# A change to a kernel

A Trainium2 kernel in raw Bass. Each change is traced through the code before it is run; then its result is given, and at the end why.

## The inputs

From the reference program:

~~~python
D_MODEL = 1024
BATCH = 1
SEQ = 512
DEPTH = 2
D_MIX = D_MODEL
W_CONV = D_MIX // 4
W_GLA = D_MIX // 4
W_MLA = D_MIX // 4
W_CFM = D_MIX // 4
SC_WIDTH = 3
GLA_HEADS = 4
GLA_DV = W_GLA // GLA_HEADS
GLA_DK = GLA_DV // 2
GLA_LOWRANK = 16
GLA_TAU = 16.0
GLA_CHUNK = 64
MLA_HEADS = 4
MLA_V_DIM = W_MLA // MLA_HEADS
MLA_NOPE = 64
MLA_ROPE = 32
MLA_Q_RANK = 256
MLA_KV_RANK = 128
ROPE_BASE = 10000.0
Q_BLOCK = 128
CFM_WIDTH = 31
D_FF = 2816
FFN_CONV_WIDTH = 3
DN_ALPHA = (2.0 * DEPTH) ** 0.25
DN_BETA = (8.0 * DEPTH) ** -0.25
EPS = 1e-5
SPLIT_SIZES = (
    W_CONV, W_CONV, W_CONV,
    GLA_HEADS * GLA_DK, GLA_HEADS * GLA_DK, W_GLA, W_GLA,
    GLA_LOWRANK, GLA_LOWRANK,
    MLA_Q_RANK, MLA_KV_RANK, MLA_ROPE,
    2 * W_CFM,
)
D_IN = sum(SPLIT_SIZES)
DEPTH_2 = 1
CTX_LEN = 256
GRID_W = 64
MIX_W = 2 * D_MODEL
SSD_HEADDIM = 64
SSD_W = 3 * MIX_W // 4
SSD_HEADS = SSD_W // SSD_HEADDIM
SSD_GROUPS = 4
SSD_HPG = SSD_HEADS // SSD_GROUPS
SSD_STATE = 128
def setup_inputs(seed=0):
    out = dict(first_inputs(seed))
    for name, value in second_inputs(seed + 1).items():
        if name != "x":
            out[name + "_2"] = value
    return out
def setup_inputs(seed=0):
    import zlib
    import numpy as np
    out = dict(_drawn_inputs(seed))
    spreads = {}
    factors = {'b_gla_a': 8.0,
     'g_gla_head': 6.704,
     'g_mla_q': 6.305,
     'g_mla_kv': 4.272,
     'g_cfm_ln': 5.17,
     'b_cfm_ln': 4.92,
     'g_branch': 3.417,
     'ctx_2': 7.158,
     'c_ctx_2': 8.0,
     'b_mod_2': 2.88,
     'norm1_w_2': 5.312,
     'norm2_w_2': 3.384,
     'conv_b_2': 21.996,
     'd_skip_2': 35.232,
     'ssd_norm_w_2': 6.205,
     'pool_scale_2': 2.799,
     'router_b_2': 6.975,
     'b1_2': 24.877,
     'b2_2': 64.0,
     'final_norm_w_2': 8.148}
    for name, (base, spread) in spreads.items():
        noise = np.random.default_rng([zlib.crc32(name.encode()), seed]).standard_normal(out[name].shape)
        drawn = base * np.exp(spread * noise) if base else spread * noise
        out[name] = jnp.asarray(drawn.astype(out[name].dtype))
    for name, factor in factors.items():
        out[name] = (out[name] * factor).astype(out[name].dtype)
    return out
~~~

## The kernel

This version passes the check below. Parts that the changes do not touch are left out, as marked.

~~~python
from contextlib import ExitStack
import numpy as np
import concourse.bass as bass
from concourse import mybir
P = 128
T = 512
TB = T // P
D = 1024
KD = D // P
DEPTH = 2
D_FF = 2816
KF = D_FF // P
# ... lines 13 to 35 left out
SSD_W = SSD_HEADS * HEAD_W
GW = HPG * HEAD_W
XC = SSD_W // P
# ... lines 39 to 49 left out
SWIGLU_ALPHA = 1.702
# ... lines 51 to 74 left out
CONST_COLS = [("ident", P), ("ones", P), ("ones_d", P), ("ones_mix", P), ("heads64", P), ("upto", P), ("after", P),
              ("inv_freq", 1), ("eps", 1), ("sin_sign", 1), ("eps2", 1), ("before", P), ("from", P), ("pool_share", len(POOL_WINDOWS) * GRID_W)]
# ... lines 77 to 100 left out
    def up(self, *names):
        self.n += 1
        for name in names:
            self.note(*name)
        return 1
# ... lines 106 to 109 left out
def build(nc, io, marks, found):
    with ExitStack() as ctx:
# ... lines 112 to 115 left out
        pe_done, act_done, dve_done = sem("pe_done"), sem("act_done"), sem("dve_done")
# ... lines 117 to 167 left out
        def const(name):
            a, n = CONST_AT[name]
            return consts[:, a:a + n]
# ... lines 171 to 248 left out
        probe = sb("probe", [P, 1])
# ... lines 250 to 277 left out
        def squares(width):
            if width == T:
                return sq[:]
            return hT[:, 0:KD * width // T, :].rearrange("p k t -> p (k t)").rearrange("p (k t) -> p k t", t=width)
# ... lines 282 to 341 left out
        def bank_of(*name):
            return banks[marks[("bank",) + name][1] if marks is not None else 0]
        @block.sync
        def _(sp):
# ... lines 346 to 386 left out
            sp.wait_ge(dve_done, when("normed", ("final",), KD - 1))
# ... lines 388 to 390 left out
        def _(pool):
# ... lines 392 to 401 left out
            pool.wait_ge(act_done, when("norm_out", ("ln2", DEPTH - 1), KD - 1))
# ... lines 403 to 419 left out
            for i in range(P // EXPERTS):
                r = slice(i * EXPERTS, (i + 1) * EXPERTS)
                nc.gpsimd.tensor_copy(idents[r, :], const("ident")[r, r]).then_inc(pool_done, did.up(("idents",)))
# ... lines 423 to 495 left out
        def _(pe):
# ... lines 497 to 552 left out
            def chunks(name, lhs, rhs, n, m=P, width=T, ready=None):
                out = bank(*name)
                for k in range(n):
                    if ready:
                        pe.wait_ge(*reached(*ready, k))
                    mm(out[0:m, 0:width], lhs(k), rhs(k), k == 0, k == n - 1, *(name if k == n - 1 else ()))
            def columns(name, w, rhs, m, width, ready):
                out, groups = bank(*name), P // m
                for k in range(KD):
                    pe.wait_ge(*reached(*ready, k))
                    o = k % groups * m
                    mm(out[o:o + m, 0:width], w[:, k, 0:m], rhs(k), k < groups, k >= KD - groups,
                       *(name if k == KD - 1 else ()))
            def norm(tag, src, at, n, ones, center=True, width=T):
                if center and tag[0] == "in":
                    out = bank("mean", tag)
                    for k in range(n):
                        pe.wait_ge(s_x[k // 2], 16)
                        mm(out[:], ones, src[:, k, :], k == 0, k == n - 1, *(("mean", tag) if k == n - 1 else ()))
                if center and tag[0] == "cfm":
                    pe.wait_ge(dve_done, when("norm_in", tag))
                    chunks(("mean", tag), lambda k: ones, lambda k: src[:, k, :], n)
                chunks(("var", tag), lambda k: ones, lambda k: squares(width)[:, at + k, :], n, width=width,
                       ready=("square", tag))
                if ("var", tag) in MOD_AT_SPOT:
                    modulation(MOD_AT_SPOT["var", tag])
# ... lines 579 to 600 left out
            ident, ones, ones_mix, ones_d = const("ident"), const("ones"), const("ones_mix"), const("ones_d")
            norm(("in",), xT, 0, KD, ones_d)
            for l in range(DEPTH):
                in_layer = state["stream"]
                project(l, "ckv", ready=("norm_out", ("in",) if l == 0 else ("ln2", l - 1)))
                for name in ("cq0", "cq1", "misc", "a0"):
                    project(l, name)
                norm(("kv", l), sq, 0, 1, ones, center=False)
# ... lines 609 to 615 left out
                pe.wait_ge(dve_done, when("normed", ("kv", l), 0))
# ... lines 617 to 680 left out
                def variance(tag, rows_of):
                    chunks(("var", tag), lambda k: ones_mix, lambda k: rows_of[:, k, :], 2, ready=("square", tag))
# ... lines 683 to 712 left out
                for c in range(2):
                    norm(("gla", l, c), sq, c, 1, const("heads64"), center=False)
# ... lines 715 to 727 left out
                for m in range(KD):
# ... lines 729 to 734 left out
                    if m > 0:
                        running("mean", ("ln1", l), xT, m - 1, ("norm_in", ("ln1", l)))
                running("mean", ("ln1", l), xT, KD - 1, ("norm_in", ("ln1", l)))
                norm(("ln1", l), xT, 0, KD, ones_d)
# ... lines 739 to 770 left out
                def up(t, c, v):
                    hi, lo = split_tile(t)
                    pe.wait_ge(dve_done, when("w_lo", l, t))
                    out = bank("up", l, c, v)
                    for k in range(KD):
                        three(out, hi, lo, h_hi, h_lo, k, k, k == 0, k == KD - 1,
                              *(("up", l, c, v) if k == KD - 1 else ()))
                    did.note("split_used", l, t)
                    used()
# ... lines 780 to 792 left out
                for t, (kind, a, b) in enumerate(FFN_SEQ):
# ... lines 794 to 801 left out
                    if kind == "down":
                        if a == FFN_PARTS - 1 and b > 0:
                            running("mean", ("ln2", l), xT, b - 1, ("norm_in", ("ln2", l)))
                        if l == DEPTH - 1 and (a, b) == (FFN_PARTS - 1, CTX_VAR):
                            norm(("ctx1",), None, 0, KD, ones_d, center=False, width=CTX)
                state["stream"] = first + 2 * KF + 3 * KD
                running("mean", ("ln2", l), xT, KD - 1, ("norm_in", ("ln2", l)))
                if l == DEPTH - 1:
                    state["job"] += 1
                norm(("ln2", l), xT, 0, KD, ones_d)
            assert state["mod"] == MOD_CHUNKS
            for k in range(KD):
                running("var", ("x1",), sq, k, ("square", ("x1",)))
# ... lines 815 to 823 left out
            columns(("dt_of", "x"), w, lambda k: xT[:, k, :], 64, T, ("norm_out", ("x1",)))
            columns(("dt_of", "c"), w, lambda k: hc[:, k, :], 64, CTX, ("norm_out", ("ctx1",)))
# ... lines 826 to 840 left out
            for c in range(XC + 2 * GROUPS):
# ... lines 842 to 847 left out
                if c < XC + GROUPS:
                    chunks(("chan", "c", c), lambda k: w[:, k, :], lambda k: hc[:, k, :], KD, width=CTX)
# ... lines 850 to 877 left out
            for b in range(NB):
                for d, tri in enumerate((const("upto"), const("from"))):
# ... lines 880 to 882 left out
            mm(bank("total")[:, 0:NB * DT_W], ones, la.rearrange("p b n -> p (b n)"), True, True, "total")
# ... lines 884 to 888 left out
            for s, (d, kind, b) in enumerate(SCAN):
                if kind == "c" and s in POOL_BEFORE:
                    pool_projection(POOL_BEFORE[s])
                if kind == "x":
# ... lines 893 to 900 left out
                    def segments(g):
                        pe.wait_ge(dve_done, when("seg_in", s, g))
                        for half in range(2):
                            mm(bank("seg", s, g, half)[:, 0:GW], const(("after", "before")[d]),
# ... lines 905 to 954 left out
            def out2_var(m):
                pe.wait_ge(*reached("square", ("x2",), m))
                mm(state["var"][:], ones_d, sq[:, m, :], m == 0, m == KD - 1, *((("var", ("x2",))) if m == KD - 1 else ()))
# ... lines 958 to 972 left out
            for half in range(2):
                outs = [bank_in(4 * half + j, "out2", 4 * half + j) for j in range(4)]
                for i, k in enumerate(MIXED_ORDER):
# ... lines 976 to 987 left out
                    if half == 1 and i == 4:
                        state["var"] = bank_in(0, "var", ("x2",))
# ... lines 990 to 1000 left out
            columns(("router",), w, lambda k: xT[:, k, :], EXPERTS, T, ("norm_out", ("x2",)))
# ... lines 1002 to 1020 left out
            for b in range(TB + 1):
                for c in range(min(b + 1, TB)):
                    mm(out[:, b * EXPERTS:(b + 1) * EXPERTS], const("before") if c == b else ones, chosen[:, c, :],
# ... lines 1024 to 1066 left out
            def expert_block(i, more):
                turn_did = Count("pe", found, ("moe" if more else "moe_last",))
                def bias(out, at):
# ... lines 1070 to 1085 left out
                                                  u_part[:, half, k * P:(k + 1) * P], ident)
                    ins.then_inc(moe_pe_done, turn_did.up(("act_t", half)))
                pe.wait_ge(moe_dve_done, in_turn(i, "xg_kept", 1, back=1))
                pe.wait_ge(moe_pool_done, in_turn(i, "sel", back=1))
                bias(banks[0:2], 0)
                for k in range(KD):
                    product(k, xg_hi, xg_lo, banks[0:2], k)
                if more:
                    pe.wait_ge(moe_pool_done, in_turn(i, "pick", back=1))
                    meta_of_slots().then_inc(moe_pe_done, turn_did.up(("meta",)))
                bias(banks[2:4], D)
                for k in range(KD):
                    product(KD + k, xg_hi, xg_lo, banks[2:4], k)
                    if k == 2:
                        act_turned(0)
                pe.wait_ge(moe_act_done, in_turn(i, "y_kept", 1, back=1))
                bias(banks[4:6], 2 * D).then_inc(moe_pe_done, turn_did.up(("y_bias",)))
                pe.wait_ge(moe_dve_done, in_turn(i, "act_lo", 0, more=more))
                for k in range(3):
                    product(2 * KD + k, act_hi, act_lo, banks[4:6], k)
                if more:
                    pe.wait_ge(moe_act_done, in_turn(i, "meta_kept", more=more))
                act_turned(1)
                if more:
                    pe.wait_ge(s_got, i * 16 + 16)
                    x_turned(0).then_inc(moe_pe_done, turn_did.up(("x_t", 0)))
                product(2 * KD + 3, act_hi, act_lo, banks[4:6], 3)
                if more:
                    x_turned(1).then_inc(moe_pe_done, turn_did.up(("x_t", 1)))
                pe.wait_ge(moe_dve_done, in_turn(i, "act_lo", 1, more=more))
                for k in range(4, KD):
                    product(2 * KD + k, act_hi, act_lo, banks[4:6], k)
                if more:
                    turn_did.close()
            last = blocks_but_last(pe)
            with pe.Fori(0, last) as i:
                expert_block(i, True)
            expert_block(last, False)
            pe.wait_ge(dve_done, when("last_rows"))
            state["job"] = 0
            for m in range(KD):
                out = bank("sums", m)
                if m % 4 == 0:
                    pe.wait_ge(moe_act_done, in_turn(last, "y_kept", m // 4, more=False))
                mm(out[:], y_slot[:, m * P:(m + 1) * P], last_rows, True, False)
                if m == 0:
                    pe.wait_ge(s_sum, 16 * TB)
                for b in range(TB):
                    mm(out[:, b * P:(b + 1) * P], h2[:, b, m * P:(m + 1) * P], ident, False, b == TB - 1,
                       *(("sums", m) if b == TB - 1 else ()))
                if m >= 2:
                    running("var", ("final",), sq, m - 2, ("square", ("final",)))
            for k in (KD - 2, KD - 1):
                running("var", ("final",), sq, k, ("square", ("final",)))
        @block.scalar
        def _(act):
            did = Count("act", found)
            norms = []
            def deviation(tag, eps="eps", width=T, scale=1.0, out=None):
                if out is None:
                    if len(norms) >= 2:
# ... lines 1147 to 1157 stand in the diff
                    act.wait_ge(dve_done, when("centred", tag, k))
                    nc.scalar.activation(sq[:, k, :], src[:, k, :], ACT.Square).then_inc(act_done, did.up(("square",
                        tag, k)))
                deviation(tag)
            def shifted(tag, src, dst, n, bcol, func=ACT.Identity):
                act.wait_ge(act_done, did.n)
                for k in range(n):
                    act.wait_ge(dve_done, when("normed", tag, k))
                    nc.scalar.activation(dst[:, k, :], src[:, k, :], func, bias=bcol(k)).then_inc(act_done,
                        did.up(("norm_out", tag, k)))
            act.wait_ge(s_const, 16)
            act.wait_ge(s_in, 16)
            nc.scalar.activation(csil[:], col2("cond", 0, 16), ACT.Silu).then_inc(act_done, did.up(("csil",)))
            layer_norm(("in",), xT, KD)
            shifted(("in",), xT, hT, KD, lambda k: col(None, "ln_in_b", k))
            act.wait_ge(dve_done, when("angles"))
            act.wait_ge(act_done, did.n)
            nc.scalar.activation(sin_t[64:128, :], sin_t[64:128, :], ACT.Sin).then_inc(act_done, did.up())
            act.wait_ge(act_done, did.n)
            nc.scalar.activation(cos_t[64:128, :], cos_t[64:128, :], ACT.Sin).then_inc(act_done, did.up(("sines",)))
            for l in range(DEPTH):
                def keep(name, func=ACT.Copy, **kw):
                    act.wait_ge(pe_done, when("full", "proj", l, name))
                    act.wait_ge(act_done, did.n)
                    nc.scalar.activation(proj[:, SLOT[name], :], bank_of("proj", l, name)[:], func,
                        **kw).then_inc(act_done, did.up(("free", "proj", l, name), ("proj", l, name)))
                for i, name in enumerate(("ckv", "cq0", "cq1")):
                    tag, k = (("kv", l), 0) if i == 0 else (("q", l), i - 1)
                    act.wait_ge(pe_done, when("full", "proj", l, name))
                    act.wait_ge(act_done, did.n)
                    nc.scalar.activation(sq[:, i, :], bank_of("proj", l, name)[:], ACT.Square).then_inc(act_done,
                        did.up(("square", tag, k)))
                    keep(name)
                keep("misc")
                keep("a0")
                deviation(("kv", l), scale=1.0 / P)
                deviation(("q", l))
                keep("a1"), keep("gate0", ACT.Sigmoid), keep("gate1", ACT.Sigmoid)
                for h in range(HEADS):
                    pair, o = h // 2, NOPE * (h % 2)
                    act.wait_ge(pe_done, when("full", "knope", l, pair))
                    act.wait_ge(act_done, did.n)
                    nc.scalar.activation(kc[0:NOPE, h, :], bank_of("knope", l, pair)[o:o + NOPE, :],
                        ACT.Copy).then_inc(act_done, did.up(("free", "knope", l, pair), ("key_nope", l, h)))
                for b in range(TB):
                    act.wait_ge(pe_done, when("full", "mv", l, b))
                    act.wait_ge(act_done, did.n)
                    nc.scalar.activation(vmla[:, b, :], bank_of("mv", l, b)[:, 0:MIX], ACT.Copy).then_inc(act_done,
                        did.up(("free", "mv", l, b), ("mv_kept", l, b)))
                def turned_out(i):
                    h, b = i // TB, i % TB
                    act.wait_ge(pe_done, when("full", "turn", l, i))
                    act.wait_ge(act_done, did.n)
                    nc.scalar.activation(probs_t[:, h % 2, :, b * P:(b + 1) * P], bank_of("turn", l,
                        i)[:].rearrange("p (s t) -> p s t", t=P), ACT.Copy).then_inc(act_done, did.up(("free",
                        "turn", l, i), ("turned", l, i)))
                def keep_latent(pair):
                    act.wait_ge(pe_done, when("full", "yc", l, pair))
                    act.wait_ge(act_done, did.n)
                    nc.scalar.activation(y[:, 4 + pair, :], bank_of("yc", l, pair)[:],
                        ACT.Copy).then_inc(act_done, did.up(("free", "yc", l, pair), ("yc", l, pair)))
                def keep_values(first):
# ... lines 1220 to 1224 left out
                keep("q", scale=DK ** -0.5)
                for i in range(HEADS * TB):
# ... lines 1227 to 1230 left out
                    nc.scalar.activation(probs[:, i % 2, :], bank_of("score", l, i)[:], ACT.Exp, bias=negmax[:,
# ... lines 1232 to 1239 left out
                    if i == DECAY_STEP + 1:
                        for d in range(2):
                            act.wait_ge(dve_done, when("la_abs", l, d))
                            nc.scalar.activation(e_la[:, d, :], e_la[:, d, :], ACT.Exp, scale=-1.0).then_inc(act_done,
                                did.up())
                        for d in range(2):
                            act.wait_ge(act_done, did.all_but(1))
                            nc.scalar.activation(e_la[:, d, :], e_la[:, d, :], ACT.Ln, bias=const("ones")[:,
# ... lines 1248 to 1255 left out
                for j in range(TB):
                    for d in range(2):
                        act.wait_ge(dve_done, when("kdec_arg", l, j, d))
                        nc.scalar.activation(kdec[:, d], kdec[:, d], ACT.Exp, scale=-1.0).then_inc(act_done,
                            did.up(("kdec_exp", l, j, d)))
                    for d in range(2):
                        if 0 < (TB - 1 - j, j)[d]:
# ... lines 1263 to 1267 left out
                            nc.scalar.activation(khat[:, d, j % 2, :], cpos[:, d, j * P:(j + 1) * P], ACT.Exp,
                                bias=cpos[:, d, a:a + 1], scale=-1.0).then_inc(act_done, did.up())
                            act.wait_ge(act_done, did.n)
                            nc.scalar.activation(qhat[:, d, j % 2, t0:t1], cpos[:, d, t0:t1], ACT.Exp, bias=cneg[:,
# ... lines 1272 to 1274 left out
                    if j == TB - 1:
                        for i, tag in enumerate((("cfm", l), ("branch", l, 0), ("branch", l, 2))):
                            deviation(tag, out=deviations[:, i, :])
# ... lines 1278 to 1309 left out
                act.wait_ge(pe_done, when("full", "var", ("branch", l, 0)))
                squared(("branch", l, 3), y[:, 6:8, :], early_squares[3])
                for c in range(2):
                    deviation(("gla", l, c))
                deviation(("branch", l, 3))
                act.wait_ge(dve_done, when("yb_gated", l))
                squared(("branch", l, 1), y[:, 2:4, :], sq[:, 2:4, :])
                deviation(("branch", l, 1))
                layer_norm(("ln1", l), xT, KD)
                def round_tile_ff(t):
                    n = when("split", l, t)
                    act.wait_ge(s_tile[n % RING], 16 * (n // RING + 1))
                    act.wait_ge(pe_done, when("split_used", l, t - NSPLIT) if t >= NSPLIT else when("full", "var", ("ln1", l)))
# ... lines 1323 to 1326 left out
                for k in range(KD):
                    act.wait_ge(dve_done, when("normed", ("ln1", l), k))
                    nc.scalar.activation(h_hi[:, k, :], xT[:, k, :], ACT.Identity, bias=col(l, "ln1_b", k)).then_inc(
                        act_done, did.up(("h_hi", l, k)))
                shifted(("ln1", l), xT, hT, KD, lambda k: col(l, "ln1_b", k))
# ... lines 1332 to 1349 left out
                for t, (kind, c, v) in enumerate(FFN_SEQ):
# ... lines 1351 to 1354 left out
                    if l == DEPTH - 1 and (kind, c) == ("down", FFN_PARTS - 1):
                        if v == CTX_VAR - 1:
                            act.wait_ge(s_ctx, 16)
                            act.wait_ge(dve_done, when("free", "down", l, 0, KD - 1))
                            for k in range(KD):
                                nc.scalar.activation(squares(CTX)[:, k, :], hc[:, k, :], ACT.Square).then_inc(act_done,
                                    did.up(("square", ("ctx1",), k)))
                        if v == CTX_VAR + 1:
                            deviation(("ctx1",), "eps2", CTX)
                        if v == CTX_VAR + 3:
                            shifted(("ctx1",), hc, hc, KD, lambda k: modv[:, k, 1:2])
# ... lines 1366 to 1379 left out
                layer_norm(("ln2", l), xT, KD)
                if l < DEPTH - 1:
                    shifted(("ln2", l), xT, hT, KD, lambda k: col(l, "ln2_b", k))
            for k in range(KD):
                act.wait_ge(dve_done, when("normed", ("ln2", DEPTH - 1), k))
                nc.scalar.activation(hT[:, k, :], xT[:, k, :], ACT.Identity, bias=col(DEPTH - 1, "ln2_b", k)).then_inc(
                    act_done, did.up(("norm_out", ("ln2", DEPTH - 1), k)))
                if k < KD // 2:
                    act.wait_ge(act_done, did.n)
                    nc.scalar.activation(sq[:, k, :], hT[:, k, :], ACT.Square).then_inc(act_done,
                        did.up(("square", ("x1",), k)))
# ... lines 1391 to 1398 left out
            deviation(("x1",), "eps2")
            shifted(("x1",), xT, xT, KD, lambda k: modv[:, k, 0:1])
            act.wait_ge(s_res, 16)
            for k in range(KD):
                act.wait_ge(act_done, when("norm_out", ("x1",), k))
                nc.scalar.activation(x_hi[:, k, :], xT[:, k, :], ACT.Copy).then_inc(act_done, did.up(("x_hi", k)))
            round_conv(1)
            for part, at, width in (("x", 0, T), ("c", T, CTX)):
                act.wait_ge(pe_done, when("full", "dt_of", part))
                act.wait_ge(act_done, did.n)
                nc.scalar.activation(dt_t[:, at:at + width], bank_of("dt_of", part)[:, 0:width],
                    ACT.Copy).then_inc(act_done, did.up(("free", "dt_of", part), ("dt_kept",)))
            def convolved_x(c):
# ... lines 1412 to 1414 left out
                nc.scalar.activation(dst, conv_x[:, c % 2], ACT.Silu, bias=col2("conv_b", c)).then_inc(act_done,
                    did.up(("conv_out", "x", c)))
            def convolved_c(c):
                act.wait_ge(dve_done, when("conv", "c", c))
                act.wait_ge(act_done, did.n)
                nc.scalar.activation(conv_c[:, c % 2], conv_c[:, c % 2], ACT.Silu, bias=col2("conv_b",
# ... lines 1421 to 1430 left out
            def keep_channels(kind, pad, width, c):
# ... lines 1432 to 1435 left out
                nc.scalar.activation(pad[:, c % 2, 2:width + 2], bank_of("chan", kind, c)[:, 0:width],
# ... lines 1437 to 1450 left out
            nc.scalar.activation(dt[:], dt[:], ACT.Exp, scale=-1.0).then_inc(act_done, did.up())
            act.wait_ge(act_done, did.n)
            nc.scalar.activation(dt[:], dt[:], ACT.Ln, bias=const("ones")[:, 0:1]).then_inc(act_done,
# ... lines 1454 to 1524 left out
            nc.scalar.activation(rs_tok[:], sumsq[:], ACT.Sqrt, bias=const("eps2"),
                scale=1.0 / SSD_W).then_inc(act_done, did.up(("tok_dev",)))
# ... lines 1527 to 1536 left out
            def round_mixed(i):
                k = MIXED_ORDER[i]
                name, scale = (("poolw", k - XC), col2("pool_scale", k - XC)) if k >= XC else (("yt", k),
                    col2("ssd_norm_w", k))
                act.wait_ge(pe_done, when("full", *name))
                nc.scalar.activation(mixed_hi[k], bank_of(*name)[:], ACT.Copy, scale=scale).then_inc(act_done,
                    did.up(("mixed_hi", k)))
            def square_out(k):
                act.wait_ge(dve_done, when("mixer_out", k))
                nc.scalar.activation(sq[:, k, :], hT[:, k, :], ACT.Square).then_inc(act_done, did.up(("square",
                    ("x2",), k)))
# ... lines 1548 to 1566 left out
            deviation(("x2",), "eps2")
            shifted(("x2",), xT, xT, KD, lambda k: modv[:, 3 * KD + k, 0:1])
# ... lines 1569 to 1586 left out
            act.wait_ge(dve_done, when("normed_all", ("x2",)))
# ... lines 1588 to 1598 left out
            def expert_block(i, more):
                turn_did = Count("act", found, ("moe" if more else "moe_last",))
                def gate_silu(half):
                    act.wait_ge(moe_dve_done, in_turn(i, "act", half, back=1))
                    act.wait_ge(s_freed, i * MOE_TILES + (half + 1) * KD)
                    nc.scalar.activation(silu[:, half, :], bank_pairs[half][:].rearrange("p (n two) -> p n two",
                        two=2)[:, :, 0], ACT.Silu, scale=SWIGLU_ALPHA).then_inc(moe_act_done, turn_did.up(("silu", half)))
                def round_act(half):
                    act.wait_ge(moe_pe_done, in_turn(i, "act_t", half, more=more))
                    nc.scalar.activation(act_hi[:, 4 * half:4 * half + 4, :], by_slot(6 + half), ACT.Copy,
                        scale=1.0 / SWIGLU_ALPHA).then_inc(moe_act_done, turn_did.up(("act_hi", half)))
                nc.scalar.activation(probe[0:1, :], const("ones")[0:1, 0:1], ACT.Silu).then_inc(moe_act_done,
                    turn_did.up())
                for t in range(SPLITS, KD + SPLITS - 1):
                    round_tile(i, t)
                gate_silu(0)
                if more:
                    act.wait_ge(moe_pe_done, in_turn(i, "meta", more=more))
                    nc.scalar.activation(meta, banks[7][:, 0:4], ACT.Copy).then_inc(moe_act_done,
                        turn_did.up(("meta_kept",)))
                for t in range(KD + SPLITS - 1, KD + SPLITS + 2):
                    round_tile(i, t)
                round_act(0)
                for t in range(KD + SPLITS + 2, 2 * KD + SPLITS - 1):
                    round_tile(i, t)
                gate_silu(1)
                for t in range(2 * KD + SPLITS - 1, MOE_TILES):
                    round_tile(i, t)
                round_act(1)
                if more:
                    for half in range(2):
                        act.wait_ge(moe_pe_done, in_turn(i, "x_t", half, more=more))
                        nc.scalar.activation(xg_hi[:, 4 * half:4 * half + 4, :], by_slot((6, 0)[half]),
                            ACT.Copy).then_inc(moe_act_done, turn_did.up(("xg_hi", half)))
                    for t in range(MOE_TILES, MOE_TILES + SPLITS):
                        round_tile(i, t)
                act.wait_ge(s_freed, i * MOE_TILES + MOE_TILES)
                act.wait_ge(moe_pool_done, in_turn(i, "gate_cur", more=more))
                act.wait_ge(s_put, i * 16 + 16)
                for n in range(2):
                    nc.scalar.activation(y_slot[:, n * 512:(n + 1) * 512], banks[4 + n], ACT.Copy,
                        scale=gate_cur).then_inc(moe_act_done, turn_did.up(("y_kept", n)))
                if more:
                    turn_did.close()
            last = blocks_but_last(act)
            with act.Fori(0, last) as i:
                expert_block(i, True)
            expert_block(last, False)
            for k in range(KD):
                act.wait_ge(dve_done, when("summed", k))
                nc.scalar.activation(sq[:, k, :], hT[:, k, :], ACT.Square).then_inc(act_done, did.up(("square",
                    ("final",), k)))
            deviation(("final",), "eps2")
        @block.vector
        def _(dve):
            did = Count("dve", found)
            norms = []
            def modulated(c):
                out = modv[:, 4 * c:4 * c + 4, :]
                dve.wait_ge(pe_done, when("full", "mod", c))
                nc.vector.tensor_reduce(out, bank_of("mod", c)[:].rearrange("p (i j r) -> p i r j", j=4, r=32)[:, :,
                    0:2, :], AX, ALU.add).then_inc(dve_done, did.up(("free", "mod", c)))
                dve.wait_ge(dve_done, did.n)
                nc.vector.tensor_tensor(out, out, col2("b_mod", 4 * c, 4).unsqueeze(2).to_broadcast([P, 4, 2]),
                    ALU.add).then_inc(dve_done, did.up())
            def inverse(tag, width=T, out=None):
                if out is None:
# ... lines 1666 to 1672 stand in the diff
                dve.wait_ge(pe_done, when("full", "mean", tag))
                mean = bank_of("mean", tag)
                dve.wait_ge(dve_done, did.n)
                for k in range(n):
                    nc.vector.tensor_tensor(src[:, k, :], src[:, k, :], mean[:], ALU.subtract).then_inc(dve_done,
                        did.up(("centred", tag, k), *([("free", "mean", tag)] if k == n - 1 else [])))
            def scaled(tag, dst, src, n, gcol, at=None):
                inv = inverse(tag, out=at)
                for k in range(n):
                    nc.vector.scalar_tensor_tensor(out=dst[:, k, :], in0=src[:, k, :], scalar=gcol(k), in1=inv,
                        op0=ALU.mult, op1=ALU.mult).then_inc(dve_done, did.up(("normed", tag, k), *([("normed_all",
                        tag)] if k == n - 1 else [])))
            def rms_scaled(tag, dst, src, gain, width=T):
                inv = inverse(tag, width)
                for k in range(KD):
                    nc.vector.scalar_tensor_tensor(out=dst[:, k, :], in0=src[:, k, :], scalar=gain(k), in1=inv,
                        op0=ALU.mult, op1=ALU.mult).then_inc(dve_done, did.up(("normed", tag, k), *([("normed_all",
                        tag)] if k == KD - 1 else [])))
            def conv(dst, padded, taps, w):
                n = len(dst)
                for j in taps:
                    for c in range(n):
                        a, b = padded(c)[:, j:j + T], w(c, j)
                        if j == 0:
                            dve.wait_ge(dve_done, did.n)
                            nc.vector.tensor_scalar(dst[c], a, b, None, ALU.mult).then_inc(dve_done, did.up())
                        else:
                            dve.wait_ge(dve_done, did.all_but(n - 1))
                            nc.vector.scalar_tensor_tensor(out=dst[c], in0=a, scalar=b, in1=dst[c], op0=ALU.mult,
                                op1=ALU.add).then_inc(dve_done, did.up())
            nc.vector.memset(padc[:], 0.0).then_inc(dve_done, did.up(("zeros",)))
            nc.vector.memset(pads[:], 0.0).then_inc(dve_done, did.up())
            dve.wait_ge(s_const, 16)
            dve.wait_ge(s_in, 16)
            q, swapped, both = slice(64, 96), slice(96, 128), slice(64, 128)
            ang, turns = score[both, 0, :], score[both, 1, :]
            centre(("in",), xT, KD)
            scaled(("in",), xT, xT, KD, lambda k: col(None, "ln_in_g", k))
            dve.wait_ge(s_pos, 32)
            nc.vector.tensor_copy(ang, pos_i[both, :]).then_inc(dve_done, did.up())
            dve.wait_ge(dve_done, did.n)
            dve.wait_ge(dve_done, did.n)
            nc.vector.tensor_scalar(ang, ang, const("inv_freq")[both, :], None, ALU.mult).then_inc(dve_done, did.up())
            dve.wait_ge(dve_done, did.n)
            for out, shift in ((sin_t, 0.0), (cos_t, 0.25)):
                o = out[both, :]
                dve.wait_ge(dve_done, did.n)
                nc.vector.tensor_scalar(turns, ang, 1.0 / TWO_PI, shift, ALU.mult, ALU.add).then_inc(dve_done,
                    did.up())
                dve.wait_ge(dve_done, did.n)
                dve.wait_ge(dve_done, did.n)
                nc.vector.tensor_scalar(turns, turns, ROUNDER, None, ALU.add).then_inc(dve_done, did.up())
                dve.wait_ge(dve_done, did.n)
                dve.wait_ge(dve_done, did.n)
                nc.vector.tensor_scalar(turns, turns, ROUNDER, None, ALU.subtract).then_inc(dve_done, did.up())
                dve.wait_ge(dve_done, did.n)
                dve.wait_ge(dve_done, did.n)
                nc.vector.scalar_tensor_tensor(out=o, in0=turns, scalar=-TWO_PI_PARTS[0], in1=ang, op0=ALU.mult,
                    op1=ALU.add).then_inc(dve_done, did.up())
                dve.wait_ge(dve_done, did.n)
                for part in TWO_PI_PARTS[1:]:
                    dve.wait_ge(dve_done, did.n)
# ... lines 1735 to 1745 left out
            nc.vector.tensor_scalar(sin_t[both, :], sin_t[both, :], const("sin_sign")[both, :], None,
                ALU.mult).then_inc(dve_done, did.up())
            for l in range(DEPTH):
# ... lines 1749 to 1762 left out
                scaled(("kv", l), ckv, ckv, 1, lambda k: col(l, "mla_kv_g"))
# ... lines 1764 to 1793 left out
                one = const("ones")[:, 0:1]
# ... lines 1795 to 1834 left out
                for i in range(HEADS * TB):
# ... lines 1836 to 1853 left out
                    nc.vector.reciprocal(rsum[:, i:i + 1], rsum[:, i:i + 1]).then_inc(dve_done, did.up())
# ... lines 1855 to 1877 left out
                for j in range(TB):
# ... lines 1879 to 1909 left out
                    for d, mask in enumerate((const("upto"), const("after"))):
# ... lines 1911 to 1945 left out
                for m in range(KD):
                    dve.wait_ge(pe_done, when("full", "mix", l, m))
                    dve.wait_ge(dve_done, did.n)
                    nc.vector.scalar_tensor_tensor(out=xT[:, m, :], in0=hT[:, m, :], scalar=ALPHA, in1=bank_of("mix",
                        l, m)[:], op0=ALU.mult, op1=ALU.add).then_inc(dve_done, did.up(("free", "mix", l, m),
                        ("norm_in", ("ln1", l), m)))
                dve.wait_ge(dve_done, did.n)
                centre(("ln1", l), xT, KD)
                scaled(("ln1", l), xT, xT, KD, lambda k: col(l, "ln1_g", k))
# ... lines 1955 to 1998 left out
                for t, (kind, a, b) in enumerate(FFN_SEQ):
# ... lines 2000 to 2003 left out
                    if l == DEPTH - 1 and (kind, a, b) == ("down", FFN_PARTS - 1, CTX_VAR + 2):
# ... lines 2005 to 2011 left out
                        rms_scaled(("ctx1",), hc, hc, lambda k: gains[:, 0, k:k + 1], CTX)
# ... lines 2013 to 2024 left out
                    names = [("free", "down", l, a, b)] + ([("norm_in", ("ln2", l), b)] if a == FFN_PARTS - 1 else [])
                    if a == 0:
                        dve.wait_ge(act_done, when("norm_out", ("ln1", l), b))
# ... lines 2028 to 2034 left out
                centre(("ln2", l), xT, KD)
                scaled(("ln2", l), xT, xT, KD, lambda k: col(l, "ln2_g", k))
            for k in range(KD // 2, KD):
                dve.wait_ge(act_done, when("norm_out", ("ln2", DEPTH - 1), k))
                nc.vector.tensor_tensor(sq[:, k, :], hT[:, k, :], hT[:, k, :], ALU.mult).then_inc(dve_done,
                    did.up(("square", ("x1",), k)))
# ... lines 2041 to 2046 left out
            rms_scaled(("x1",), xT, hT, lambda k: gains[:, 1, k:k + 1])
# ... lines 2048 to 2062 left out
            def convolve(c):
# ... lines 2064 to 2067 left out
                for kind, pad, dst, width in [("x", pad_x, conv_x, T), ("c", pad_c, conv_c, CTX)]:
# ... lines 2069 to 2073 left out
                    for j in range(SSD_TAPS):
                        out, a, w = dst[:, c % 2], pad[:, c % 2, j:j + width], col2("conv_w", c * SSD_TAPS + j)
# ... lines 2076 to 2105 left out
            nc.vector.tensor_tensor(wdec[:], wdec[:], dt[:], ALU.mult).then_inc(dve_done, did.up(("free", "total")))
# ... lines 2107 to 2110 left out
            for s, (d, kind, b) in enumerate(SCAN):
# ... lines 2112 to 2127 left out
                else:
                    mask = const(("upto", "from")[d])
# ... lines 2130 to 2199 left out
                        nc.vector.tensor_copy(st, src).then_inc(dve_done, did.up(("free", "st", s, g), ("state", s)))
                    else:
                        dve.wait_ge(dve_done, did.n)
                        nc.vector.tensor_tensor(st, st, src, ALU.add).then_inc(dve_done, did.up(("free", "st", s, g),
                            ("state", s)))
# ... lines 2205 to 2214 left out
            def pool_window(g):
# ... lines 2216 to 2230 left out
                share = const("pool_share")[:, g * GRID_W:(g + 1) * GRID_W].unsqueeze(1).to_broadcast([P, GRID_ROWS, GRID_W])
# ... lines 2232 to 2254 left out
            def rest_of_mixed(i):
                k = MIXED_ORDER[i]
                name, scale = (("poolw", k - XC), col2("pool_scale", k - XC)) if k >= XC else (("yt", k),
                    col2("ssd_norm_w", k))
                dve.wait_ge(act_done, when("mixed_hi", k))
                nc.vector.scalar_tensor_tensor(out=mixed_lo[k], in0=bank_of(*name)[:], scalar=scale,
# ... lines 2261 to 2267 left out
            for b in range(TB):
                rest_of_mixed(b)
                rest_of_out2(b)
                if b == 0:
                    dve.wait_ge(act_done, when("tok_dev"))
                    nc.vector.reciprocal(rs_tok[:], rs_tok[:]).then_inc(dve_done, did.up())
# ... lines 2274 to 2293 left out
            rms_scaled(("x2",), xT, hT, lambda k: gains[:, 2, k:k + 1])
# ... lines 2295 to 2328 left out
            nc.vector.reciprocal(gate_sum, gate_sum).then_inc(dve_done, did.up())
# ... lines 2330 to 2354 left out
            one = const("ones")[:, 0:1]
# ... lines 2356 to 2429 left out
                    nc.vector.scalar_tensor_tensor(out=act_lo[:, c, :], in0=by_slot(6 + half), scalar=1.0 / SWIGLU_ALPHA,
                        in1=act_hi[:, c, :].bitcast(F32), op0=ALU.mult, op1=ALU.subtract).then_inc(moe_dve_done,
                        turn_did.up(("act_lo", half)))
                for t in range(SPLITS, KD + SPLITS - 1):
                    rest_of_tile(i, t)
                swiglu(0)
                for t in range(KD + SPLITS - 1, KD + SPLITS + 2):
                    rest_of_tile(i, t)
                rest_of_act(0)
                for t in range(KD + SPLITS + 2, 2 * KD + SPLITS - 1):
                    rest_of_tile(i, t)
                swiglu(1)
                for t in range(2 * KD + SPLITS - 1, 2 * KD + SPLITS + 1):
                    rest_of_tile(i, t)
                rest_of_act(1)
                rest_of_tile(i, 2 * KD + SPLITS + 1)
                if more:
                    for half in range(2):
                        c = slice(4 * half, 4 * half + 4)
                        dve.wait_ge(moe_act_done, in_turn(i, "xg_hi", half, more=more))
                        nc.vector.tensor_tensor(xg_lo[:, c, :], by_slot((6, 0)[half]), xg_hi[:, c, :].bitcast(F32),
                            ALU.subtract).then_inc(moe_dve_done, turn_did.up(("xg_kept", half)))
                    for t in range(MOE_TILES, MOE_TILES + SPLITS):
                        rest_of_tile(i, t)
                    dve.wait_ge(moe_dve_done, own_turn(i, turn_did))
                    turn_did.close()
            last = blocks_but_last(dve)
            with dve.Fori(0, last) as i:
                expert_block(i, True)
            expert_block(last, False)
            dve.wait_ge(moe_pool_done, in_turn(last, "gate_cur", more=False))
            nc.vector.tensor_scalar(last_rows, iota, row_next, None, ALU.is_equal).then_inc(dve_done,
                did.up(("last_rows",)))
            for m in range(KD):
                dve.wait_ge(pe_done, when("full", "sums", m))
                nc.vector.scalar_tensor_tensor(out=hT[:, m, :], in0=bank_of("sums", m), scalar=modv[:, 5 * KD + m, 0:1],
                    in1=hT[:, m, :], op0=ALU.mult, op1=ALU.add).then_inc(dve_done, did.up(("summed", m),
                    ("free", "sums", m)))
            rms_scaled(("final",), xT, hT, lambda k: col2("final_w", k))
MIXED = XC + 4
MIXED_ORDER = list(range(XC, XC + 4)) + list(range(8, XC)) + list(range(8))
TURN_AHEAD = 2
PADS_LATE = 3
MOD_AT = DEPTH * (len(PROJ) + 4 + KD + 2 * KF + -(-KF // 8) * KD)
FFN_PARTS = -(-KF // 8)
FFN_SEQ = []
for _p in range(FFN_PARTS):
    _cs = range(8 * _p + (_p > 0), min(8 * _p + 9, KF))
    FFN_SEQ += [("up", _c, _v) for _c in _cs for _v in range(2)]
    FFN_SEQ += [("down", _p, _m) for _m in range(KD)]
MOD_BEHIND = (7, 16, 25, 34, 43)
MIX_OPEN = 6
MOD_CHUNKS = 6 * D // T
MOD_AT_SPOT, MOD_TURNED_AT = {}, {}
for _l in range(DEPTH):
    MOD_AT_SPOT["var", ("ln1", _l)] = _l * (len(MOD_BEHIND) + 1)
    MOD_TURNED_AT[_l, 3] = _l * (len(MOD_BEHIND) + 1)
    for _i, _t in enumerate(MOD_BEHIND):
        MOD_AT_SPOT[_l, _t] = _l * (len(MOD_BEHIND) + 1) + 1 + _i
        MOD_TURNED_AT[_l, _t + 3] = _l * (len(MOD_BEHIND) + 1) + 1 + _i
assert DEPTH * (len(MOD_BEHIND) + 1) == MOD_CHUNKS
SCAN = [(0, "c", 0), (1, "c", 1), (0, "c", 1), (1, "c", 0)]
# ... lines 2492 to 2497 stand in the diff
SCAN_PREV = {s: s - 2 for s in range(2, len(SCAN))}
SCAN_BEFORE_X = {s: s - 1 if s > 2 * CB else None for s in range(2 * CB, len(SCAN))}
def _parts():
    out, left = [], TWO_PI
    for bits in (10, 11, 24):
        e = np.floor(np.log2(left))
        unit = 2.0 ** (e + 1 - bits)
        part = np.floor(left / unit) * unit if bits < 24 else float(np.float32(left))
        out.append(float(part))
        left -= part
    return out
TWO_PI_PARTS = _parts()
PI_BELOW = 3.1415925
BOUND = 1e30
def _cols(a):
    return np.ascontiguousarray(a.reshape(-1, P).T)
def _taps(w):
    k, c = w.shape
    return w.reshape(k, c // P, P).transpose(2, 1, 0).reshape(P, -1)
def _tiles(w):
    k, m = w.shape[0] // P, w.shape[1] // P
    full = -(-k // 8) * 8
    out = np.zeros((m, full // 8, P, 8, P), w.dtype)
    v = w.reshape(k, P, m, P).transpose(2, 0, 1, 3)
    for i in range(k):
        out[:, i // 8, :, i % 8, :] = v[:, i]
    return out.reshape(m * (full // 8), P, TILE)
def layer_tiles(inp, l):
    w = inp["w_in"][l]
    zeros = lambda n: np.zeros((D, n), w.dtype)
    cut, at = {}, 0
    for name, n in (("b", 256), ("c", 256), ("h", 256), ("q", 128), ("k", 128), ("gv", 256), ("gg", 256), ("ga", 32),
                    ("cq", 256), ("ckv", 128), ("kr", 32), ("a", 256), ("gate", 256)):
        cut[name] = w[:, at:at + n]
        at += n
    kr = cut["kr"]
    cut["misc"] = np.concatenate([cut["ga"], zeros(32), kr, kr[:, 16:], kr[:, :16]], 1)
    pick = lambda n: cut[n] if n in cut else cut[n[:-1]][:, int(n[-1]) * P:(int(n[-1]) + 1) * P]
    out = [_tiles(pick(n)) for n in PROJ[:10]]
    gv = cut["gv"].reshape(2, 4, P, MIX).transpose(0, 2, 1, 3).reshape(2, P, TILE)
    out.append(gv)
    out += [_tiles(pick(n)) for n in PROJ[10:]]
    uq = inp["w_mla_uq"][l].reshape(2, P, HEADS, NOPE + ROPE)
    uq = np.concatenate([uq, uq[..., 80:96], uq[..., 64:80]], 3).transpose(1, 0, 2, 3).reshape(1, P, TILE)
    ukv = inp["w_mla_ukv"][l].reshape(P, HEADS, 2, 64).transpose(0, 2, 1, 3).reshape(P, 512)
    up = np.zeros((P, 512), w.dtype)
    up[0:16, 0:128] = inp["w_gla_a_up"][l, 0]
    up[16:32, 128:256] = inp["w_gla_a_up"][l, 1]
    out += [uq, np.concatenate([ukv, up], 1)[None], _tiles(inp["w_out"][l])]
    ff = _tiles(inp["w_ffn_up"][l])
    out.append(np.stack([ff[:KF], ff[KF:]], 1).reshape(2 * KF, P, TILE))
    out.append(_tiles(inp["w_ffn_down"][l]))
    return out
def constants():
    f = np.float32
    t = np.arange(P)
    out = {"ident": np.eye(P), "ones": np.ones((P, P)), "ones_d": np.full((P, P), 1 / D),
           "ones_mix": np.full((P, P), 1 / MIX),
           "heads64": (t[:, None] // 64 == t[None] // 64) / 64, "upto": t[:, None] <= t[None],
           "after": t[:, None] > t[None], "eps2": np.full((P, 1), EPS2), "before": t[:, None] < t[None],
           "from": t[:, None] >= t[None], "eps": np.full((P, 1), EPS)}
    inv = f(10000.0) ** (-np.arange(0, ROPE, 2, dtype=f) / f(ROPE))
# ... lines 2560 to 2614 left out
~~~

## The check

Each version is built for the chip and then run in the instruction-level simulator with its race detector on. The run must end, and the outputs must be finite and agree with the reference within bounds. A version can fail by a data race, a semaphore race, a deadlock, NaN or inf, wrong values, a read of memory that it has not written, or a refusal by the build. The simulator fills memory that was never written with NaN and refuses most reads of bytes that still belong to an earlier tile.

## Change 1, to the kernel above

~~~diff
--- before.py
+++ after.py
@@ -1147,11 +1147,13 @@
                         act.wait_ge(dve_done, when("normed_all", norms[-2]))
                     out = rstd[:, len(norms) % 2, 0:width]
                     norms.append(tag)
-                nc.scalar.activation(probe[0:1, :], const("ones")[0:1, 0:1], ACT.Sqrt).then_inc(act_done, did.up())
+                root = ACT.Abs_reciprocal_sqrt if tag[0] in ROOT_REFINED else ACT.Sqrt
+                nc.scalar.activation(probe[0:1, :], const("ones")[0:1, 0:1], root).then_inc(act_done, did.up())
                 act.wait_ge(pe_done, when("full", "var", tag))
                 act.wait_ge(act_done, did.n)
-                nc.scalar.activation(out, bank_of("var", tag)[:, 0:width], ACT.Sqrt, bias=const(eps),
-                    scale=scale).then_inc(act_done, did.up(("free", "var", tag), ("deviation", tag)))
+                nc.scalar.activation(out, bank_of("var", tag)[:, 0:width], root, bias=const(eps),
+                    scale=scale).then_inc(act_done, did.up(("deviation", tag), *([] if tag[0] in ROOT_REFINED else
+                    [("free", "var", tag)])))
             def layer_norm(tag, src, n):
                 act.wait_ge(act_done, did.n)
                 for k in range(n):
@@ -1666,7 +1668,20 @@
                     out = rstd[:, len(norms) % 2, 0:width]
                     norms.append(tag)
                 dve.wait_ge(act_done, when("deviation", tag))
-                nc.vector.reciprocal(out, out).then_inc(dve_done, did.up())
+                if tag[0] not in ROOT_REFINED:
+                    nc.vector.reciprocal(out, out).then_inc(dve_done, did.up())
+                    dve.wait_ge(dve_done, did.n)
+                    return out
+                var = bank_of("var", tag)[:, 0:width]
+                eps = const("eps2" if tag[0] in ("x1", "ctx1", "x2", "final") else "eps")
+                nc.vector.scalar_tensor_tensor(out=var, in0=var, scalar=eps, in1=out, op0=ALU.add,
+                    op1=ALU.mult).then_inc(dve_done, did.up())
+                dve.wait_ge(dve_done, did.n)
+                nc.vector.scalar_tensor_tensor(out=var, in0=var, scalar=-0.5, in1=out, op0=ALU.mult,
+                    op1=ALU.mult).then_inc(dve_done, did.up())
+                dve.wait_ge(dve_done, did.n)
+                nc.vector.scalar_tensor_tensor(out=out, in0=var, scalar=1.5, in1=out, op0=ALU.add,
+                    op1=ALU.mult).then_inc(dve_done, did.up(("free", "var", tag)))
                 dve.wait_ge(dve_done, did.n)
                 return out
             def centre(tag, src, n):
@@ -2492,6 +2507,7 @@
 for _b in range(TB):
     SCAN += [(0, "x", _b), (1, "x", TB - 1 - _b)]
 Z_BESIDE = 8
+ROOT_REFINED = ("in", "ln1", "ln2", "x1", "x2", "final")
 POOL_BEFORE = {2: 2, 2 * CB: 3}
 CTX_VAR = 3
 PAD_TILES = 5
~~~

### Trace

1. The diff in order.
 - `deviation` (ACT): `root` is `ACT.Abs_reciprocal_sqrt` for tags in `ROOT_REFINED`, else `ACT.Sqrt`. It is used on `probe[0:1, :]` and on the var bank into `out`.
 - Same hunk: for those tags the increment no longer notes `("free", "var", tag)`. It still notes `("deviation", tag)` and adds one to `act_done`.
 - `inverse` (DVE): other tags keep the reciprocal. Refined tags run three `scalar_tensor_tensor` instructions over the var bank in PSUM and `out` in SBUF, each adding one to `dve_done`, and the last notes the bank as free.
 - Module level: the tuple `ROOT_REFINED`.

2. Arithmetic. With v = var + eps and r = `out`, the first DVE line gives (var + eps)·r. The second gives (v·r)·(-0.5)·r = -0.5·v·r². The third gives (-0.5·v·r² + 1.5)·r. That is one Newton step for 1/sqrt(v), and `op0` then `op1` are in the needed order. For v = 4 and r = 0.49: 1.96, then -0.4802, then 1.0198·0.49 = 0.4997, closer to 0.5. The old path returned 1/sqrt(v) after the reciprocal, so the meaning of `out` to its users is unchanged.

3. Does DVE use the same scale and eps as ACT? DVE applies no scale. The printed caller with a scale is `deviation(("kv", l), scale=1.0 / P)`, and "kv" is not refined. `layer_norm` ends in `deviation(tag)`, so "in", "ln1" and "ln2" use `"eps"`. The calls for "x1", "x2" and "final" pass `"eps2"`. The DVE selection names x1, ctx1, x2 and final for `eps2`, so each refined tag matches; ctx1 returns earlier. Both sides agree tag by tag.

4. Two kinds of tag could be mixed between engines. Both sides test `tag[0]`: `("in",)`, `("ln1", l)`, `("x1",)`. "branch", "gla", "q", "kv", "cfm" and "ctx1" miss on both, so ACT writes a square root and DVE takes its reciprocal. `ROOT_REFINED` is defined after `build`, beside `CTX_VAR` and `SCAN`, which engine bodies also use; the name resolves when the body runs.

5. Operand legality. First DVE line: `in0=var` is PSUM [128, 512], `in1=out` is SBUF, the scalar is a [P, 1] column of `consts`, and the output is PSUM. The Trainium skill's PSUM page permits one tensor input from PSUM on VectorE and asks for 4-byte writes there; a pointer scalar does not count as a tensor input. The bank holds fp32 matmul sums, 512 × 4 = 2048 bytes, exactly one bank. Input and output coincide element for element, so no partial overlap arises. All operands start at partition 0, so `out` and the eps column share a quadrant.

6. Is eps loaded before the first use? DVE runs `dve.wait_ge(s_const, 16)` before `centre(("in",), xT, KD)`, and `scaled(("in",), ...)` follows that. Every later use is behind the same wait.

7. Does DVE touch the bank too early? ACT waits `pe_done` for `("full", "var", tag)` before it reads. Its increment for `("deviation", tag)` sits on that reading activation. DVE waits for it before the first line. So PE's write, ACT's read and DVE's accesses form a chain, and ACT has no further access to this bank for the tag.

8. The three DVE lines depend on each other. The first writes `var`, then `dve.wait_ge(dve_done, did.n)`; the second rewrites `var`, then the same wait; the third reads `var` and writes `out`, then the retained wait precedes `return out`. Thus counts n+1, n+2, n+3 are each awaited before the next use. No stale same-engine read remains.

9. Can PE reuse the bank while DVE still works in it? The free note has moved to the third line, after the last bank access. Nothing reads `var` later. The body of `bank` is left out. Printed notes show both forms already: ACT notes `("free", "proj", l, name)` and DVE notes `("free", "mix", l, m)`, so freeing is not restricted to ACT. `pe.wait_ge(*reached(...))` also takes semaphore and count together, including `("square", ("x1",), k)`, which ACT produces for k = 0..3 and DVE for 4..7. An explicit wait on an omitted line cannot be tested.

10. Does the later free close a cycle? Take "in": after var, PE's `project(l, "ckv", ready=("norm_out", ("in",) ...))` needs ACT's output, which needs `normed`, hence `inverse` has already finished. For ("ln1", l), PE may run `modulation`; DVE goes directly from `centre` to `scaled`, whose missing inputs are PE's var and ACT's deviation, not modulation. For ("ln2", l), the same pair stands adjacent. The next work needs its norm output: the next layer's projection, or x1 squares at the last layer.

11. x1 and x2: their printed columns wait on `norm_out` of ("x1",) and ("x2",). x2 places var with `bank_in(0, "var", ("x2",))`; the router follows `norm_out`, so the later expert blocks inherit completion of the DVE accesses. Final: `state["job"] = 0`, and sums 3 to 7 follow the opening at m = 2, after which the bank is not asked for again. No printed wait of DVE before `inverse` depends on a later claimant of var.

12. `rstd` slots: `norms.append(tag)` remains unconditional inside the `out is None` path on ACT and as retained context on DVE, so indexes still alternate equally. Before a third use ACT waits `normed_all` of `norms[-2]`; DVE notes that after the last read of the returned slot. The in-place third write therefore ends before replacement.

13. Is the new function accepted? The Trainium skill warns of `Rsqrt` and `Reciprocal` accuracy, and does not mention `Abs_reciprocal_sqrt`. The input is variance plus positive eps, so absolute value does not alter it, and the Newton step shrinks a modest fitting error. The probe and the real activation use the same `root`, with the same operands as before. Its presence in the enum and the simulator is not shown, which leaves a small build risk.

14. No fault follows from the printed lines. The riskiest new access is DVE's in-place PSUM rewrite; `dve.wait_ge(act_done, when("deviation", tag))` closes its start, and the free note on the third instruction closes its end. The forecast is a pass, with residual risk in the unseen bank bookkeeping and the function's support.

Verdict before the run: it passes the check (chance of passing: 80 in 100).

### Result

The version passed the check. It also gave the right result on a Trainium2 chip.

## Why change 1 passed

A near version deadlocked:

~~~text
DeadlockException: Deadlock detected!
simulate(): machine quiescent with 10 timeline(s) still parked — deadlock:
  Core 0: PE waits for DVE, DVE waits for ACT, ACT waits for PE.
  The program has branches, so an instruction said to be still to come may never run.
  Core 0: PE is stuck at I-2000 (EventSemaphore, just before kernel.py:511): dve_done (Sem102) is 277 and must be >= 290. DVE I-14661 (TensorScalarPtr, kernel.py:1677) would add 1, but DVE is stuck at it; 1637 more instructions would add to it.
[cut]
~~~

From that version to this one:

~~~diff
--- before.py
+++ after.py
@@ -1148,11 +1148,11 @@
                     out = rstd[:, len(norms) % 2, 0:width]
                     norms.append(tag)
-                root = ACT.Sqrt if scale != 1.0 else ACT.Abs_reciprocal_sqrt
+                root = ACT.Abs_reciprocal_sqrt if tag[0] in ROOT_REFINED else ACT.Sqrt
                 nc.scalar.activation(probe[0:1, :], const("ones")[0:1, 0:1], root).then_inc(act_done, did.up())
                 act.wait_ge(pe_done, when("full", "var", tag))
                 act.wait_ge(act_done, did.n)
                 nc.scalar.activation(out, bank_of("var", tag)[:, 0:width], root, bias=const(eps),
-                    scale=scale).then_inc(act_done, did.up(("deviation", tag), *([("free", "var", tag)] if scale != 1.0
-                    else [])))
+                    scale=scale).then_inc(act_done, did.up(("deviation", tag), *([] if tag[0] in ROOT_REFINED else
+                    [("free", "var", tag)])))
             def layer_norm(tag, src, n):
                 act.wait_ge(act_done, did.n)
@@ -1669,5 +1669,5 @@
                     norms.append(tag)
                 dve.wait_ge(act_done, when("deviation", tag))
-                if tag[0] == "kv":
+                if tag[0] not in ROOT_REFINED:
                     nc.vector.reciprocal(out, out).then_inc(dve_done, did.up())
                     dve.wait_ge(dve_done, did.n)
@@ -2508,4 +2508,5 @@
     SCAN += [(0, "x", _b), (1, "x", TB - 1 - _b)]
 Z_BESIDE = 8
+ROOT_REFINED = ("in", "ln1", "ln2", "x1", "x2", "final")
 POOL_BEFORE = {2: 2, 2 * CB: 3}
 CTX_VAR = 3
~~~

The change could most easily have broken through the later release of the variance bank. For a refined tag the note `("free", "var", tag)` moves from ACT's activation to DVE's third `scalar_tensor_tensor`, so whatever PE puts next in that bank waits for DVE to reach `inverse`.

The near version did this for every tag except `kv`. Its run shows PE at a wait with `dve_done` at 277 and needing 290. DVE was stuck at the first `scalar_tensor_tensor` of `inverse`, which sits behind `dve.wait_ge(act_done, when("deviation", tag))`. ACT was waiting for PE. The message names no tag. Likely it is one whose `deviation` runs in a group ahead of DVE's use, such as `("cfm", l)`, `("branch", l, 0)` and `("branch", l, 2)` into `deviations`, or the `gla` and `branch` calls after them.

`ROOT_REFINED = ("in", "ln1", "ln2", "x1", "x2", "final")` leaves those tags on Sqrt, with ACT releasing the bank. For `in`, `ln1` and `ln2`, `centre` leads straight to `scaled`, and the PE work that follows mostly needs the norm's output. The deciding rule, that a release must not sit behind work which depends on what the waiting engine has queued behind that bank, comes from the message and the code. The allocation body, `bank`, is not printed.

The trace in hindsight. Step 10 decided it: it asked whether the later release closes a cycle and answered for `in`, `ln1` and `ln2`; step 11 covered `x1`, `x2` and `final`. 

Steps 9 to 11 rest on the left-out bodies of `bank`, `bank_in` and `running`. Step 4 lists the unrefined tags without asking why they were left out; the near run answers that for at least one of them, though not for `kv`, which it too left on Sqrt.

The result settles step 13's doubt over `Abs_reciprocal_sqrt`: the build and the simulator accept it. The correct result on the chip shows that it serves there too.

To carry over. When the release of a PSUM bank moves from one engine to another that reaches it later, check for each tag that nothing the new engine must finish first depends on PE work queued behind that bank; tags whose statistics are taken in a group ahead of their use are the ones to trace.
